# A change to a kernel

A Trainium2 kernel in raw Bass. Each change is traced through the code before it is run; then its result is given, and at the end why.

## The inputs

From the reference program:

~~~python
D_MODEL = 1024
BATCH = 1
SEQ = 512
DEPTH = 2
CHUNK = 64
N_META = 16
HEAD_DIM = 64
N_Q_HEADS = D_MODEL // HEAD_DIM
N_KV_HEADS = N_Q_HEADS // 4
GROUP = N_Q_HEADS // N_KV_HEADS
WINDOW = 128
WINDOW_CHUNKS = WINDOW // CHUNK
CONV_CH = D_MODEL
CONV_K = 31
D_FF = ((8 * D_MODEL // 3 + 127) // 128) * 128
Q_W = N_Q_HEADS * HEAD_DIM
KV_W = N_KV_HEADS * HEAD_DIM
P_IN = 2 * CONV_CH + Q_W + 2 * KV_W + 2 * D_MODEL
EPS = 1e-6
NEG = -1e30
kernel_name = "hybrid_conformer_swa_sink_meta"
_drawn_inputs = setup_inputs
def setup_inputs(seed: int = 0) -> dict:
    key = jax.random.key(seed)
    ks = jax.random.split(key, 24)
    nrm = lambda k, shape, s: jax.random.normal(k, shape, jnp.float32) * s
    gain = lambda k, shape: 1.0 + nrm(k, shape, 0.05)
    return {
        "x": nrm(ks[0], (BATCH, SEQ, D_MODEL), 1.0),
        "meta_tokens": nrm(ks[1], (N_META, D_MODEL), 1.0),
        "ffn1_norm": gain(ks[2], (DEPTH, D_MODEL)),
        "ffn1_w_in": nrm(ks[3], (DEPTH, D_MODEL, 2 * D_FF), D_MODEL ** -0.5),
        "ffn1_w_out": nrm(ks[4], (DEPTH, D_FF, D_MODEL), D_FF ** -0.5),
        "mix_norm": gain(ks[5], (DEPTH, D_MODEL)),
        "w_in": nrm(ks[6], (DEPTH, D_MODEL, P_IN), D_MODEL ** -0.5),
        "gate_bias": nrm(ks[7], (DEPTH, 2 * D_MODEL), 0.02),
        "conv_w": nrm(ks[8], (DEPTH, CONV_K, CONV_CH), CONV_K ** -0.5),
        "conv_b": nrm(ks[9], (DEPTH, CONV_CH), 0.02),
        "conv_ln_g": gain(ks[10], (DEPTH, CONV_CH)),
        "conv_ln_b": nrm(ks[11], (DEPTH, CONV_CH), 0.02),
        "conv_w_out": nrm(ks[12], (DEPTH, CONV_CH, D_MODEL), CONV_CH ** -0.5),
        "q_norm": gain(ks[13], (DEPTH, HEAD_DIM)),
        "k_norm": gain(ks[14], (DEPTH, HEAD_DIM)),
        "attn_sinks": nrm(ks[15], (DEPTH, N_Q_HEADS), 0.5),
        "attn_w_out": nrm(ks[16], (DEPTH, Q_W, D_MODEL), Q_W ** -0.5),
        "w_out": nrm(ks[17], (DEPTH, D_MODEL, D_MODEL), D_MODEL ** -0.5),
        "ffn2_norm": gain(ks[18], (DEPTH, D_MODEL)),
        "ffn2_w_in": nrm(ks[19], (DEPTH, D_MODEL, 2 * D_FF), D_MODEL ** -0.5),
        "ffn2_w_out": nrm(ks[20], (DEPTH, D_FF, D_MODEL), D_FF ** -0.5),
    }
def setup_inputs(seed=0):
    import zlib
    import numpy as np
    out = dict(_drawn_inputs(seed))
    spreads = {}
    factors = {'gate_bias': 8.0,
     'conv_b': 3.191,
     'conv_ln_b': 6.589,
     'q_norm': 8.0,
     'k_norm': 8.0,
     'attn_sinks': 8.0}
    for name, (base, spread) in spreads.items():
        noise = np.random.default_rng([zlib.crc32(name.encode()), seed]).standard_normal(out[name].shape)
        drawn = base * np.exp(spread * noise) if base else spread * noise
        out[name] = __import__('jax').numpy.asarray(drawn.astype(out[name].dtype))
    for name, factor in factors.items():
        out[name] = (out[name] * factor).astype(out[name].dtype)
    return out
~~~

## The kernel

This version passes the check below. Parts that the changes do not touch are left out, as marked.

~~~python
from contextlib import ExitStack
import concourse.bass as bass
from concourse import mybir
F32, F32R = mybir.dt.float32, mybir.dt.float32r
ACT = mybir.ActivationFunctionType
ALU = mybir.AluOpType
AX = mybir.AxisListType
P = 128
DEPTH, D, SEQ, META = 2, 1024, 512, 16
CHUNK, HD, CONV_K = 64, 64, 31
FF = 2816
NT = META + SEQ
NH = NT // 2
LAST = DEPTH - 1
KD, KF = D // P, FF // P
KB = KF // 2
NQ, NKV = D // HD, D // HD // 4
GROUPS = NKV
NCH = SEQ // CHUNK
PAD = CHUNK - META
WIN = 2 * CHUNK
NEG = -1e30
EPS = 1e-6
O_B, O_Q = D, 2 * D
O_K = O_Q + NQ * HD
O_V = O_K + NKV * HD
O_GA = O_V + NKV * HD
O_GB = O_GA + D
R_FFN1, R_MIX, R_FFN2, R_CB, R_LG, R_LB, R_GA, R_GB, R_CW = range(9)
ROWS = R_CW + CONV_K
TB_GATE, TB_CONV = R_GA * DEPTH, R_CW * DEPTH
A, B, GA, GB = "a", "b", "ga", "gb"
FILL = [
# ... lines 34 to 36 left out
    [(GA, 4), (GB, 4), (GA, 5), (GB, 5), (GA, 6), (GB, 6), (GA, 7), (GB, 7)],
]
CONSTS = 4
PAR, PAR_SINK = 16 * 10, 16 * 2
PRE = 2
GB_N = 11
TAPS = (9, 8, 7, 6, 7, 8, 3, 7, 4, 5, 8)
LATE = 9
U_SLOTS = 4
LN_SUMS = 2 * KD - 1
B_IN1, B_OUT1, B_MIX = 0, 2 * KF, 2 * KF + 2 * KD
B_ATT = B_MIX + GROUPS * GB_N
B_CONV, B_MO = B_ATT + KD, B_ATT + 2 * KD
B_IN2 = B_MO + KD
B_OUT2 = B_IN2 + 2 * KF
NBLK = B_OUT2 + 2 * KD
T_IN1, T_OUT1, T_MIX = 0, 2 * KF, 2 * KF + KD
T_ATT = T_MIX + GROUPS * GB_N
T_CONV, T_MO = T_ATT + KD, T_ATT + 2 * KD
T_IN2 = T_MO + KD
T_OUT2 = T_IN2 + 2 * KF
NOUT = T_OUT2 + KD
NPOS = 1 + NCH
SB = 3
NBAT = NPOS // SB
WK = WIN + META
NS = 2 * SB * WK
PW = max(NS, 3 * NT // 2)
MB = 2 * META
# ... lines 66 to 78 left out
ORDER = tap_order()
STEP_OF = {tap: n + 1 for n, tap in enumerate(ORDER)}
def tok0(pos):
    return 0 if pos == 0 else META + CHUNK * (pos - 1)
def npos(pos):
    return META if pos == 0 else CHUNK
def build(nc, x, meta_tokens, ffn1_norm, ffn1_w_in, ffn1_w_out, mix_norm, w_in, gate_bias, conv_w,
# ... lines 86 to 89 left out
    with ctx:
        def sb(name, shape, dt=F32, at=ctx):
            return at.enter_context(nc.sbuf_tensor(name, shape, dt))
        def sem(name):
            return ctx.enter_context(nc.semaphore(name))
        resid = sb("resid", [P, KD, NT])
        xh, xl = sb("xh", [P, KD, NT], F32R), sb("xl", [P, KD, NT], F32R)
        raw = sb("raw", [P, 2, KB, P])
        wh, wl = sb("wh", [P, 2, KB, P], F32R), sb("wl", [P, 2, KB, P], F32R)
# ... lines 99 to 114 left out
        eps1, eps64, halves = sb("eps1", [P, 1]), sb("eps64", [P, 1]), sb("halves", [P, 2])
# ... lines 116 to 126 left out
        ah, al = sb("ah", [P, KD, NT], F32R, mix), sb("al", [P, KD, NT], F32R, mix)
# ... lines 128 to 140 left out
        mh, ml = sb("mh", [P, KD, NT], F32R, mix), sb("ml", [P, KD, NT], F32R, mix)
        mix.close()
        done = ExitStack()
# ... lines 144 to 148 left out
        po = ctx.enter_context(nc.psum_tensor("po", [P, 4, 512], F32))
        pstat = ctx.enter_context(nc.psum_tensor("pstat", [P, 2, 512], F32))
        ptr = ctx.enter_context(nc.psum_tensor("ptr", [P, 512], F32))
        pov = ctx.enter_context(nc.psum_tensor("pov", [P, 512], F32))
# ... lines 153 to 155 left out
        def score_col(i, h):
            return (2 * i + h) // SB * 512 + (2 * i + h) % SB * WK
        def s_win(i):
            a, step = score_col(i, 0), score_col(i, 1) + META - score_col(i, 0)
            return sflat[:, a:a + 2 * step].rearrange("p (h n) -> p h n", h=2)[:, :, 0:WIN]
        def drops(l, which):
            return l == LAST and which == 2
        def first(post):
            return META if post else 0
        def bank(ps, post):
            return ps[:, 0:1, 0:SEQ] if post else ps[:, 0:2, 0:NH]
        def slot(s, post=False):
            return bank(po[:, 2 * s:2 * s + 2, :], post)
        def cols(ap, post=False):
            if post:
                return ap[:, META:].rearrange("p (h n) -> p h n", h=1)
            return two(ap)
        def pieces(post):
            return [(0, META, SEQ)] if post else [(h, h * NH, NH) for h in range(2)]
        def two(ap):
            return ap.rearrange("p (h n) -> p h n", h=2)
        def two1(ap):
            return ap.rearrange("p k (h n) -> p (k h) n", h=2)
        raw_in = [sem("raw_in0"), sem("raw_in1")]
        hi_done = sem("hi_done")
        lo_done = sem("lo_done")
        blk_used = sem("blk_used")
        out_taken = sem("out_taken")
        pre_in = sem("pre_in")
        par_in, sink_in = sem("par_in"), sem("sink_in")
        const_done, halves_done = sem("const_done"), sem("halves_done")
        pre_tr, pre_cp = sem("pre_tr"), sem("pre_cp")
# ... lines 188 to 208 left out
            sem(f"ln_{n}") for n in ("std", "r", "y", "silu", "hi", "lo"))
        mg_sum, mg_hi, mg_lo = (sem(f"mg_{n}") for n in ("sum", "hi", "lo"))
        fin_tr, fin_cp, fin_out = sem("fin_tr"), sem("fin_cp"), sem("fin_out")
        block = ctx.enter_context(nc.Block())
        def blk(l, n):
            return l * NBLK + n
        def tile(l, n):
            return l * NOUT + n
        def norm(l, which):
            return l * 3 + which
        def lead(l):
            return 1 if l == LAST else 0
        def place(l, g, pos):
            if l == LAST:
                return l * GROUPS * NPOS + g * (NPOS - 1) + pos - 1
            return (l * GROUPS + g) * NPOS + pos
        def o_from(l, b):
            return tok0(max(b * SB, lead(l)))
        def short(l, g, i):
            return l == LAST and (i < 2 or i > 2 and FILL[g][i - 3][0] in (GA, GB))
        @block.sync
        def _(sp):
            for i in range(4):
                sp.dma_start(xin[:, i, :], x[0, i * P:(i + 1) * P, :]).then_inc(pre_in, 16)
            sp.dma_start(xmeta[:, :], meta_tokens).then_inc(pre_in, 16)
            def load_block(l, n, s, halves):
                sp.wait_ge(lo_done, blk(l, n) + 1)
                for dst, src in halves:
                    sp.dma_start(dst, src).then_inc(raw_in[s], 16)
            def square(l, n, s, w, col, layer=None):
                src = rows(w)
                layer = l if layer is None else layer
                load_block(l, n, s, [
                    (raw[:, s, k:k + 4, :],
                     src[:, bass.ds(layer, 1), k:k + 4, bass.ds(col, P)].rearrange("p l k n -> p (l k) n"))
                    for k in (4, 0)])
            def ffn_pair(l, layer, n_in, w_i, t):
                square(l, n_in + 2 * t, 0, w_i, t * P, layer)
                square(l, n_in + 2 * t + 1, 1, w_i, t * P + FF, layer)
            def ffn_loads(l, n_in, n_out, w_i, w_o, start):
                with sp.Fori(start, KF) as t:
                    ffn_pair(l, l, n_in, w_i, t)
                src = rows(w_o)
                with sp.Fori(0, KD) as m:
                    for s in range(2):
                        load_block(l, n_out + 2 * m + s, s, [
                            (raw[:, s, a:b, :],
                             src[:, bass.ds(l, 1), s * KB + a:s * KB + b, bass.ds(m * P, P)]
                             .rearrange("p l k n -> p (l k) n"))
                            for a, b in ((0, 6), (6, KB))])
            ffn_pair(0, 0, B_IN1, ffn1_w_in, 0)
            for l in range(DEPTH):
                ffn_loads(l, B_IN1, B_OUT1, ffn1_w_in, ffn1_w_out, 1)
                src = rows(w_in)
                for g in range(GROUPS):
                    for i in range(GB_N):
                        n = B_MIX + g * GB_N + i
                        if i == 2:
                            load_block(l, n, n % 2, [
                                (raw[:, n % 2, 0:KD, a:a + HD],
                                 src[:, bass.ds(l, 1), :, c + HD * g:c + HD * g + HD]
                                 .rearrange("p l k n -> p (l k) n"))
                                for a, c in ((0, O_K), (HD, O_V))])
                        else:
                            if i < 2:
                                col = O_Q + (2 * g + i) * P
                            else:
                                kind, j = FILL[g][i - 3]
                                col = {A: 0, B: O_B, GA: O_GA, GB: O_GB}[kind] + j * P
                            square(l, n, n % 2, w_in, col)
                        if i == 7:
                            sp.wait_ge(kn_ready, l * GROUPS + g + 1)
                            sp.dma_start(kn[HD:P, 1, PAD:], kn[0:HD, 0, PAD:]).then_inc(kn_dup, 16)
                for n0, w in ((B_ATT, attn_w_out), (B_CONV, conv_w_out), (B_MO, w_out)):
                    with sp.Fori(0, KD // 2) as i:
                        for s in range(2):
                            square(l, n0 + 2 * i + s, s, w, i * 2 * P + s * P)
                ffn_loads(l, B_IN2, B_OUT2, ffn2_w_in, ffn2_w_out, 0)
                if l < LAST:
                    ffn_pair(l + 1, l + 1, B_IN1, ffn1_w_in, 0)
            for i in range(4):
                sp.wait_ge(fin_cp, i + 1)
                sp.dma_start(out[0, i * P:(i + 1) * P, :], yout[:, i, :]).then_inc(fin_out, 16)
            sp.wait_ge(fin_out, 64)
        @block.gpsimd
        def _(pool):
            nc.gpsimd.memset(eps64[:, :], HD * EPS).then_inc(lo_done, 2)
            nc.gpsimd.memset(ident[:, :], 0.0).then_inc(const_done, 1)
            nc.gpsimd.memset(ones[:, :], 1.0).then_inc(const_done, 1)
            nc.gpsimd.memset(eps1[:, :], EPS).then_inc(const_done, 1)
            pool.wait_ge(const_done, 3)
            nc.gpsimd.affine_select(out=ident[:, :], in_=ident[:, :], compare_op=ALU.not_equal, fill=1.0,
                                    base=0, pattern=[[-1, P]], channel_multiplier=1).then_inc(const_done, 1)
            def lo(l, n, s, k):
                pool.wait_ge(hi_done, blk(l, n) + 1)
                nc.gpsimd.tensor_tensor(wl[:, s, 0:k, :], raw[:, s, 0:k, :],
                                        wh[:, s, 0:k, :].bitcast(F32), ALU.subtract).then_inc(lo_done, 1)
            for l in range(DEPTH):
                for n0, count, k in ((B_IN1, 2 * KF, KD), (B_OUT1, 2 * KD, KB),
                                     (B_MIX, B_IN2 - B_MIX, KD),
                                     (B_IN2, 2 * KF, KD), (B_OUT2, 2 * KD, KB)):
                    with pool.Fori(0, count // 2) as i:
                        for s in range(2):
                            lo(l, n0 + 2 * i + s, s, k)
        @block.scalar
        def _(act):
            func = nc.scalar.activation
            for row, src in ((R_FFN1, ffn1_norm), (R_MIX, mix_norm), (R_FFN2, ffn2_norm),
# ... lines 317 to 327 left out
            def hi(l, half, s, k):
                pair = l * (NBLK // 2) + half
                act.wait_ge(raw_in[s], pair * 32 + 32)
                act.wait_ge(blk_used, pair * 2 + s + 1)
                func(wh[:, s, 0:k, :], raw[:, s, 0:k, :], ACT.Copy).then_inc(hi_done, 1)
            def x_parts(l, which, m, s, gain):
                act.wait_ge(acc_done, norm(l, which) * (KD + 2) + m + 1)
                t = first(drops(l, which))
                xm = resid[:, bass.ds(m, 1), t:].rearrange("p k n -> p (k n)")
                func(xh[:, bass.ds(m, 1), t:].rearrange("p k n -> p (k n)"), xm, ACT.Identity,
                     scale=gain).then_inc(x_hi, 1)
                func(sq_of(which)[:, s, t:], xm, ACT.Square).then_inc(x_sq, 1)
            def sq_of(which):
                return sq_m if which == 2 else sq_f[:, :, :]
            def gain_of(row, m):
                if row is None:
                    return gnext[:, bass.ds(m, 1)]
                return lp[:, bass.ds(m, 1), row:row + 1].rearrange("p a b -> p (a b)")
            def std(l, which):
                act.wait_ge(stat_ready, norm(l, which) + 1)
                post = drops(l, which)
                func(cols(t0[:, :], post), bank(pstat, post), ACT.Sqrt, bias=eps1[:, :], scale=1.0 / D)\
                    .then_inc(std_ready, 1)
            def ffn_in(l, half, f, n_in, t_in, which, nxt):
                a = first(drops(l, which))
                def step(t, begins, last):
                    def hi_s(s):
                        hi(l, nxt[0] // 2 if last else half + t + 1, s, nxt[1] if last else KD)
                    if begins:
                        std(l, which)
                    hi_s(0)
                    act.wait_ge(out_taken, tile(l, t_in) + 2 * t + 3)
                    func(t0[:, a:], t0[:, a:], ACT.Silu).then_inc(silu_done, 1)
                    hi_s(1)
                    act.wait_ge(out_taken, tile(l, t_in) + 2 * t + 4)
                    func(hh[:, bass.ds(t, 1), a:].rearrange("p k n -> p (k n)"), t1[:, a:], ACT.Copy)\
                        .then_inc(h_hi, 1)
                step(0, True, False)
                with act.Fori(1, KF - 1) as t:
                    step(t, False, False)
                step(KF - 1, False, True)
            def resid_out(l, half, t_out, which, row, nxt):
                lw, ww = (l, which) if which < 3 else (l + 1, 0)
                def step(i, last):
                    for j in range(2):
                        m = 2 * i + j
                        for s in range(2):
                            if last and j:
                                if nxt:
                                    hi(l, nxt[0] // 2, s, nxt[1])
                            else:
                                hi(l, half + m + 1, s, KB)
                        x_out(m, j)
                def x_out(m, j):
                    if lw == DEPTH:
                        return
                    act.wait_ge(out_taken, tile(l, t_out) + m + 3)
                    x_parts(lw, ww, m, j, gain_of(row, m))
# ... lines 386 to 393 left out
            def attn_exp(l, g, b, i):
                if b == 0 and i < lead(l):
                    return
                if i == (lead(l) if b == 0 else 0):
                    act.wait_ge(m_ready, (l * GROUPS + g) * NBAT + b + 1)
                for h in range(2):
                    scale, bias = qrms[:, b * SB + i, h:h + 1], negm[:, i, h:h + 1]
                    at = (2 * i + h) * WK
                    func(pw[:, (b + 1) % 2, at:at + WK], sflat[:, score_col(i, h):score_col(i, h) + WK],
                         ACT.Exp, scale=scale, bias=bias, accum_out=psum[:, i, h:h + 1])
                if i == SB - 1:
                    func(sexp[:, :, :], sdif[:, :, :], ACT.Exp).then_inc(exp_done, 1)
            def take_pt(l, g, pos):
                if pos < lead(l):
                    return
                n = place(l, g, pos)
                act.wait_ge(tr_ready, n + 1)
                act.wait_ge(pv_done, n + 1)
                if pos:
                    func(pt[:, :, :], ptr[:, 0:2 * P].rearrange("p (h n) -> p h n", h=2), ACT.Copy)
                func(ptm[:, :], ptr[0:MB, 2 * P:3 * P], ACT.Copy).then_inc(pt_ready, 1)
            def o_view(ap3, l, b):
                lo_, hi_ = o_from(l, b), tok0(b * SB + SB - 1) + CHUNK
                return ap3[:, :, lo_:hi_], pov[:, 0:384].rearrange("p (j n) -> p j n", j=2)[:, :, 0:hi_ - lo_]
            def take_o(l, g, b):
                act.wait_ge(pv_done, place(l, g, (b + 1) * SB) + 1)
                dst, src = o_view(ah[:, 2 * g:2 * g + 2, :], l, b)
                func(dst, src, ACT.Copy).then_inc(o_hi, 1)
            def head_std(l, g):
                act.wait_ge(qk_stat, l * GROUPS + g + 1)
                func(qstd[:, lead(l):, :], qss[:, lead(l):, :], ACT.Sqrt, bias=eps64[:, :]).then_inc(qstd_ready, 1)
                func(two(t0[0:HD, :]), pstat[0:HD, :, 0:NH], ACT.Sqrt, bias=eps1[0:HD, :],
                     scale=1.0 / HD).then_inc(kstd_ready, 1)
                func(vw[:, :, :], ptr[:, :].rearrange("p (c d) -> p c d", d=HD), ACT.Copy)
                func(vm[0:META, 0:HD], pov[0:META, 64:64 + HD], ACT.Copy)
                func(vm[:, HD:P], pov[0:MB, 128:128 + HD], ACT.Copy).then_inc(v_ready, 1)
            def fill_tanh(l, g, i):
                kind, j = FILL[g][i - 3]
                if kind == A:
                    return
                act.wait_ge(out_taken, tile(l, T_MIX) + g * GB_N + i + 3)
                if kind == B:
                    func(t1[:, :], t1[:, :], ACT.Tanh, scale=0.5).then_inc(tanh_done, 1)
                else:
                    buf, row = (ga, R_GA) if kind == GA else (gb, R_GB)
                    a = first(l == LAST)
                    func(buf[:, j, a:], buf[:, j, a:], ACT.Tanh, scale=0.5,
                         bias=lp[:, j, row:row + 1])
            def square_q(l, g, j):
                act.wait_ge(out_taken, tile(l, T_MIX) + g * GB_N + j + 3)
                a = first(l == LAST)
                func(qsq[:, a:, j], qb[:, a:, j], ACT.Square).then_inc(qsq_ready, 1)
            for l in range(DEPTH):
# ... lines 447 to 453 left out
                    def h(i):
                        n = B_MIX + g * GB_N + i + 2
                        hi(l, n // 2, n % 2, KD)
# ... lines 457 to 510 left out
                def block_hi(n):
                    hi(l, n // 2, n % 2, KD)
# ... lines 513 to 527 left out
                for k in range(KD):
# ... lines 529 to 531 left out
                    act.wait_ge(ln_silu, l * KD + k + 1)
                    func(xh[:, k, a:], cv[:, k, a:], ACT.Copy).then_inc(ln_hi, 1)
                    if k in (2, 6):
                        block_hi(B_ATT + (7 if k == 2 else 8))
                block_hi(B_ATT + 9)
                for m in range(KD):
                    block_hi(B_CONV + 2 + m)
                    act.wait_ge(mg_sum, l * KD + m + 1)
                    func(mh[:, m, a:], t1[:, a:], ACT.Copy).then_inc(mg_hi, 1)
                _, x_out = resid_out(l, 0, T_MO, 2, R_FFN2, None)
                with act.Fori(0, KD // 2) as i:
# ... lines 543 to 548 left out
                    step(i, False)
                step(KD // 2 - 1, True)
        @block.tensor
        def _(pe):
            mm, tr = nc.tensor.matmul, nc.tensor.transpose
            def products(l, n, s, out_slot, kt, mh_, ml_, begin=True, last=True, before=None, mid=None,
                         k0=0, done=True, post=False):
                pe.wait_ge(lo_done, blk(l, n) + 3)
                for k in range(k0, kt):
                    if before:
                        before(k)
                    if mid and k == (kt - 2 if before else kt // 2):
                        mid()
                    for w, v, end in ((wh, mh_, False), (wh, ml_, False), (wl, mh_, True)):
                        for h, t, width in pieces(post):
                            ins = mm(po[:, 2 * out_slot + h, 0:width], w[:, s, k, :],
                                     v[:, k, t:t + width],
                                     start=begin and k == 0 and w is wh and v is mh_,
                                     stop=last and k == kt - 1 and end, skip_group_check=True)
                if done:
                    ins.then_inc(blk_used, 1)
            def free(l, t):
                pe.wait_ge(out_taken, tile(l, t) + 1)
            def stat(l, which):
                acc = acc_m if which == 2 else acc_f[:, :]
                pe.wait_ge(acc_done, (norm(l, which) + 1) * (KD + 2))
                for h, t, width in pieces(drops(l, which)):
                    ins = mm(pstat[:, h, 0:width], ones[:, :], acc[:, t:t + width], start=True, stop=True)
                ins.then_inc(stat_ready, 1)
            def x_tile(l, which):
                return lambda k: pe.wait_ge(x_lo, norm(l, which) * KD + k + 1)
            def ffn_in(l, n_in, t_in, which):
                post = drops(l, which)
                def step(t, begins):
                    free(l, t_in + 2 * t)
                    products(l, n_in + 2 * t, 0, 0, KD, xh, xl, before=x_tile(l, which) if begins else None,
                             mid=(lambda: stat(l, which)) if begins else None, post=post)
                    free(l, t_in + 2 * t + 1)
                    products(l, n_in + 2 * t + 1, 1, 1, KD, xh, xl, post=post)
                step(0, True)
                with pe.Fori(1, KF) as t:
                    step(t, False)
            def ffn_out(l, f, n_out, t_out):
                post = drops(l, 2 * f)
                def step(i, begins):
                    for j in range(2):
                        free(l, t_out + 2 * i + j)
                        for s in range(2):
                            if begins and j == 0:
                                pe.wait_ge(h_lo, (l * 2 + f) * KF + KB * (s + 1))
                            products(l, n_out + 4 * i + 2 * j + s, s, j, KB,
                                     hh[:, s * KB:(s + 1) * KB, :], hl[:, s * KB:(s + 1) * KB, :],
                                     begin=s == 0, last=s == 1, post=post)
                step(0, True)
                with pe.Fori(1, KD // 2) as i:
                    step(i, False)
            pe.wait_ge(const_done, CONSTS)
            pe.wait_ge(halves_done, 4)
            tr(ptr[:, 0:P], ident[:, :], ident[:, :]).then_inc(blk_used, 2)
            mm(ptr[:, 0:1], ident[:, :], ones[:, 0:1], start=True, stop=True).then_inc(pv_done, 1)
            pe.wait_ge(par_in, PAR)
            nr = DEPTH * ROWS
            for k in range(KD):
                tr(pstat[:, k // 4, (k % 4) * nr:(k % 4 + 1) * nr], prow[:, k * P:(k + 1) * P],
                   ident[0:nr, 0:nr])
            tr(pov[0:HD, 0:2 * DEPTH], qkrow[:, :], ident[0:4, 0:4]).then_inc(pre_tr, 1)
            pe.wait_ge(pre_in, 80)
            for k in range(KD):
                s = k % 2
                if k >= 2:
                    pe.wait_ge(pre_cp, PRE + k - 1)
                for i in range(4):
                    tr(po[:, 2 * s, i * P:(i + 1) * P], xin[:, i, k * P:(k + 1) * P], ident[:, :])
                tr(po[:, 2 * s + 1, 0:META], xmeta[:, k * P:(k + 1) * P],
                   ident[0:META, 0:META]).then_inc(pre_tr, 1)
            pe.wait_ge(pre_cp, PRE + KD)
            def head_stats(l, g):
                pe.wait_ge(ksq_ready, l * GROUPS + g + 1)
                pe.wait_ge(qsq_ready, 2 * (l * GROUPS + g) + 2)
                pe.wait_ge(o_lo, (l * GROUPS + g) * NBAT + 1)
                for pos in range(lead(l), NPOS):
                    mm(qss[:, pos, :], qsq[:, tok0(pos):tok0(pos) + CHUNK, :].rearrange("p n j -> p (n j)"),
# ... lines 631 to 639 left out
            def scores(l, g, b):
                n = (l * GROUPS + g) * NBAT + b
                if b == 0:
                    pe.wait_ge(kn_dup, 16 * (l * GROUPS + g + 1))
                else:
                    pe.wait_ge(exp_done, n)
                for i in range(lead(l) if b == 0 else 0, SB):
                    pos = b * SB + i
# ... lines 648 to 666 left out
            def turn(l, g, pos):
                if pos < lead(l):
                    return
                n = place(l, g, pos)
                b, i = pos // SB, pos % SB
                pe.wait_ge(p_ready, (l * GROUPS + g) * NBAT + b + 1)
                pe.wait_ge(pt_ready, n + 1)
                if pos:
                    for h in range(2):
                        at = (2 * i + h) * WK + h * META
                        tr(ptr[:, h * P:(h + 1) * P], pw[:, (b + 1) % 2, at:at + WIN], ident[:, :])
                at = 2 * i * WK + WIN
                tr(ptr[0:MB, 2 * P:3 * P], pw[:, (b + 1) % 2, at:at + MB], ident[:, :])\
                    .then_inc(tr_ready, 1)
            def mix_values(l, g, pos):
# ... lines 682 to 684 left out
                b = pos // SB
                pe.wait_ge(pt_ready, n + 2)
                if pos == max(b * SB, lead(l)):
                    pe.wait_ge(o_lo, (l * GROUPS + g) * NBAT + b + 1)
                w, off = npos(pos), tok0(pos) - o_from(l, b)
                dst = pov[:, 0:384].rearrange("p (j n) -> p j n", j=2)[:, :, off:off + w]
# ... lines 691 to 695 left out
                mm(dst, vm[:, :], cut(ptm[:, :]), start=pos == 0, stop=True,
                   skip_group_check=True).then_inc(pv_done, 1)
            def mixer_in(l):
                for g in range(GROUPS):
                    T = lambda pos, gg=g: turn(l, gg, pos)
                    V = lambda pos, gg=g: mix_values(l, gg, pos)
                    S = lambda b, gg=g: scores(l, gg, b)
                    before = g - 1
                    def do(*steps):
                        return lambda: [f() for f in steps]
# ... lines 706 to 723 left out
            def attn_out_start(l):
                g = GROUPS - 1
                V = lambda pos: mix_values(l, g, pos)
                T = lambda pos: turn(l, g, pos)
                for m in range(2):
                    free(l, T_ATT + m)
                    products(l, B_ATT + m, m, m, KD - 2, ah, al, last=False, done=False, post=l == LAST,
                             mid=(lambda: (V(6), T(7))) if m == 0 else (lambda: V(8)))
                    if m == 0:
                        V(7)
                        T(8)
                pe.wait_ge(o_lo, (l + 1) * GROUPS * NBAT + 1)
                for m in range(2):
                    products(l, B_ATT + m, m, m, KD, ah, al, begin=False, k0=KD - 2, post=l == LAST)
            for l in range(DEPTH):
                post = l == LAST
                ffn_in(l, B_IN1, T_IN1, 0)
                ffn_out(l, 0, B_OUT1, T_OUT1)
                mixer_in(l)
                attn_out_start(l)
                def ln_sum(count, done):
                    pe.wait_ge(ln_acc, l * LN_SUMS + count)
                    for h, t, width in pieces(post):
                        ins = mm(pstat[:, h, 0:width], ones[:, :], acc_m[:, t:t + width],
                                 start=True, stop=True)
                    ins.then_inc(done, 1)
                ln_sum(KD - 1, ln_mu)
                for m in range(2, KD):
                    free(l, T_ATT + m)
                    products(l, B_ATT + m, m % 2, m % 2, KD, ah, al, post=post,
                             mid=(lambda: ln_sum(LN_SUMS, ln_var)) if m == 4 else None)
                for m in range(KD):
                    free(l, T_CONV + m)
                    products(l, B_CONV + m, m % 2, m % 2, KD, xh, xl, post=post,
                             before=(lambda k: pe.wait_ge(ln_lo, l * KD + k + 1)) if m == 0 else None)
                for m in range(KD):
                    free(l, T_MO + m)
                    products(l, B_MO + m, m % 2, m % 2, KD, mh, ml, post=post,
                             before=(lambda k: pe.wait_ge(mg_lo, l * KD + k + 1)) if m == 0 else None)
                ffn_in(l, B_IN2, T_IN2, 2)
                ffn_out(l, 1, B_OUT2, T_OUT2)
            pe.wait_ge(out_taken, DEPTH * NOUT + 2)
            for i in range(4):
                s = i % 2
                if i >= 2:
                    pe.wait_ge(fin_cp, i - 1)
                for k in range(KD):
                    ins = tr(po[:, 2 * s + k // 4, (k % 4) * P:(k % 4 + 1) * P],
# ... lines 772 to 774 left out
        def _(dve):
            tt, ts, stt = nc.vector.tensor_tensor, nc.vector.tensor_scalar, nc.vector.scalar_tensor_tensor
            flat = lambda ap: ap.rearrange("p k n -> p (k n)")
            def at(ap, m, t=0):
                return flat(ap[:, bass.ds(m, 1), t:])
# ... lines 780 to 791 left out
            def x_lo_part(l, which, m, s, gain):
                n = norm(l, which)
                sq, acc = (sq_m, acc_m) if which == 2 else (sq_f[:, :, :], acc_f[:, :])
                t = first(drops(l, which))
                dve.wait_ge(x_hi, n * KD + m + 1)
                stt(at(xl, m, t), at(resid, m, t), gain, at(xh, m, t).bitcast(F32),
                    ALU.mult, ALU.subtract).then_inc(x_lo, 1)
                dve.wait_ge(x_sq, n * KD + m + 1)
                dve.wait_ge(acc_done, n * (KD + 2) + m + 2)
                tt(acc[:, t:], acc[:, t:], sq[:, s, t:], ALU.add).then_inc(acc_done, 1)
            for k in range(KD + 1):
                if k < KD:
# ... lines 804 to 812 left out
            def ready(l, n):
                dve.wait_ge(blk_used, blk(l, n) + 3)
            def rms_of(l, which):
                dve.wait_ge(std_ready, norm(l, which) + 1)
                t = first(drops(l, which))
                nc.vector.reciprocal(rms[:, t:], t0[:, t:]).then_inc(rms_ready, 1)
            def ffn_in(l, f, n_in, t_in, which):
                rms_of(l, which)
                post = drops(l, which)
                a = first(post)
                def step(t):
                    n = (l * 2 + f) * KF + t
                    dve.wait_ge(rms_ready, norm(l, which) + 1)
                    ready(l, n_in + 2 * t)
                    tt(cols(t0[:, :], post), slot(0, post), cols(rms[:, :], post), ALU.mult).then_inc(out_taken, 1)
                    dve.wait_ge(silu_done, n + 1)
                    tt(t0[:, a:], t0[:, a:], rms[:, a:], ALU.mult).then_inc(sr_done, 1)
                    ready(l, n_in + 2 * t + 1)
                    dve.wait_ge(sr_done, n + 1)
                    tt(cols(t1[:, :], post), slot(1, post), cols(t0[:, :], post), ALU.mult).then_inc(out_taken, 1)
                    dve.wait_ge(h_hi, n + 1)
                    tt(at(hl, t, a), t1[:, a:], at(hh, t, a).bitcast(F32), ALU.subtract).then_inc(h_lo, 1)
                with dve.Fori(0, KF) as t:
                    step(t)
# ... lines 837 to 853 left out
            def taps(l, begin, last):
                a = first(l == LAST)
                for j, k in ORDER[begin:last]:
                    u = ub[:, j % U_SLOTS, k + a:k + NT]
                    w = lp[:, j, R_CW + k:R_CW + k + 1]
                    if k == 0:
                        dve.wait_ge(u_ready, l * KD + j + 1)
                        ts(cv[:, j, a:], u, w, lp[:, j, R_CB:R_CB + 1], ALU.mult, ALU.add).then_inc(conv_step, 1)
                    else:
                        dve.wait_ge(conv_step, l * KD * CONV_K + STEP_OF[j, k - 1])
                        stt(cv[:, j, a:], u, w, cv[:, j, a:], ALU.mult, ALU.add).then_inc(conv_step, 1)
# ... lines 865 to 882 left out
            def glu(l, g, i):
                if i < 3 or FILL[g][i - 3][0] != B:
                    return 0
                j = FILL[g][i - 3][1]
                dve.wait_ge(tanh_done, l * KD + j + 1)
                u = ub[:, j % U_SLOTS, CONV_K - 1:]
                stt(u, t1[:, :], 1.0, u, ALU.add, ALU.mult).then_inc(u_ready, 1)
                return 1
            def head_rms(l, g):
                n = l * GROUPS + g
                dve.wait_ge(qstd_ready, n + 1)
                nc.vector.reciprocal(qrms[:, :, :], qstd[:, :, :]).then_inc(qrms_ready, 1)
                dve.wait_ge(kstd_ready, n + 1)
                dve.wait_ge(qrms_ready, n + 1)
                ts(nqrms[:, :, :], qrms[:, :, :], -1.0, None, ALU.mult)
                nc.vector.reciprocal(t0[0:HD, :], t0[0:HD, :]).then_inc(krms_ready, 1)
                dve.wait_ge(krms_ready, n + 1)
                stt(kn[0:HD, 0, PAD:], kvp[0:HD, PAD:], lgkq[:, :], t0[0:HD, :], ALU.mult, ALU.mult)\
                    .then_inc(kn_ready, 1)
            MAX_STEPS, DEN_STEPS = 2, 2
            def row_max(l, g, b):
# ... lines 904 to 917 left out
                ns = lsink[:, g:g + 1, :].to_broadcast([P, SB, 2])
                tt(negm[:, :, :], negm[:, :, :], ns, ALU.min).then_inc(neg_step, 1)
                dve.wait_ge(neg_step, n + 1)
                tt(sdif[:, :, :], negm[:, :, :], ns, ALU.subtract).then_inc(m_ready, 1)
            def norm_p(l, g, b):
                n = (l * GROUPS + g) * NBAT + b
                dve.wait_ge(exp_done, n + 1)
                tt(rden[:, :, :], psum[:, :, :], sexp[:, :, :], ALU.add).then_inc(den_step, 1)
                dve.wait_ge(den_step, DEN_STEPS * n + 1)
                nc.vector.reciprocal(rden[:, :, :], rden[:, :, :]).then_inc(den_step, 1)
                dve.wait_ge(den_step, DEN_STEPS * n + 2)
                w = pw[:, (b + 1) % 2, 0:NS].rearrange("p (t k) -> p t k", k=WK)
                rd = rden[:, :, :].rearrange("p i (h o) -> p (i h) o", o=1)
                r = 2 * lead(l) if b == 0 else 0
                tt(w[:, r:, :], w[:, r:, :], rd[:, r:, :].to_broadcast([P, 2 * SB - r, WK]), ALU.mult)\
                    .then_inc(p_ready, 1)
            def o_lo_part(l, g, b):
                dve.wait_ge(o_hi, (l * GROUPS + g) * NBAT + b + 1)
                a, z = o_from(l, b), tok0(b * SB + SB - 1) + CHUNK
                src = pov[:, 0:384].rearrange("p (j n) -> p j n", j=2)[:, :, 0:z - a]
                js = slice(2 * g, 2 * g + 2)
                tt(al[:, js, a:z], src, ah[:, js, a:z].bitcast(F32), ALU.subtract).then_inc(o_lo, 1)
            for l in range(DEPTH):
                dve.wait_ge(x_sq, norm(l, 0) * KD + KD)
                dve.wait_ge(x_lo, norm(l, 0) * KD + KD)
                single = prm[:, :, 0:TB_GATE].rearrange("p k (r l) -> p k r l", l=DEPTH)
                nc.vector.tensor_copy(lp[:, :, 0:R_GA],
                                      single[:, :, :, bass.ds(l, 1)].rearrange("p k r o -> p k (r o)"))
                nc.vector.tensor_copy(lp[:, :, R_GA:R_CW], prm[:, :, bass.ds(l * 2 + TB_GATE, 2)])
# ... lines 947 to 955 left out
                ts(lsink[:, :, :], lsink[:, :, :], -1.0, None, ALU.mult)
                ts(lp[:, :, R_GA:R_GB + 1], lp[:, :, R_GA:R_GB + 1], 0.5, None, ALU.mult).then_inc(lay, 1)
                dve.wait_ge(lay, l + 1)
                ffn_in(l, 0, B_IN1, T_IN1, 0)
# ... lines 960 to 969 left out
                for g in range(GROUPS):
                    for i in range(GB_N):
# ... lines 972 to 984 left out
                            row_max(l, g, 2)
                        if i == 10:
                            o_lo_part(l, g, 1)
                        n = tap
                        while n < min(tap + TAPS[i], len(ORDER)) and ORDER[n][0] < inputs:
                            n += 1
                        taps(l, tap, n)
                        tap = n
                        inputs += glu(l, g, i)
                        if i == 6:
                            row_max(l, g, 1)
                        if i == 9:
                            norm_p(l, g, 2)
                post = l == LAST
                a = first(post)
                def take_att(m):
                    ready(l, B_ATT + m)
                    stt(cols(gb[:, m, :], post), cols(gb[:, m, :], post), 1.0, slot(m % 2, post), ALU.add, ALU.mult)\
                        .then_inc(out_taken, 1)
# ... lines 1004 to 1020 left out
                for k in range(KD + 1):
# ... lines 1022 to 1024 left out
                    if k:
# ... lines 1026 to 1028 left out
                        else:
                            dve.wait_ge(ln_acc, n + KD - 1 + k - 1)
                            tt(acc_m[:, a:], acc_m[:, a:], sq_m[:, (k - 1) % 2, a:], ALU.add).then_inc(ln_acc, 1)
                    if k == 4:
                        take_att(2)
# ... lines 1034 to 1038 left out
                for k in range(KD + 1):
                    if k < KD:
                        tt(cv[:, k, a:], cv[:, k, a:], rms[:, a:], ALU.mult).then_inc(ln_y, 1)
                    if k:
                        dve.wait_ge(ln_hi, l * KD + k)
# ... lines 1044 to 1066 left out
_INS = ["x", "meta_tokens", "ffn1_norm", "ffn1_w_in", "ffn1_w_out", "mix_norm", "w_in", "gate_bias",
        "conv_w", "conv_b", "conv_ln_g", "conv_ln_b", "conv_w_out", "q_norm", "k_norm", "attn_sinks",
        "attn_w_out", "w_out", "ffn2_norm", "ffn2_w_in", "ffn2_w_out"]
def kernel(**inputs):
# ... lines 1071 to 1075 left out
    for name in _INS:
        a = np.ascontiguousarray(inputs[name])
        arrays[f"in_{name}"] = a
        args.append(nc.dram_tensor(f"in_{name}", a.shape, mybir.dt.from_np(a.dtype), kind="ExternalInput").ap())
    out = nc.dram_tensor("out_0", (1, SEQ, D), F32, kind="ExternalOutput").ap()
# ... lines 1081 to 1084 left out
~~~

## The check

Each version is built for the chip and then run in the instruction-level simulator with its race detector on. The run must end, and the outputs must be finite and agree with the reference within bounds. A version can fail by a data race, a semaphore race, a deadlock, NaN or inf, wrong values, a read of memory that it has not written, or a refusal by the build. The simulator fills memory that was never written with NaN and refuses most reads of bytes that still belong to an earlier tile.

## Change 1, to the kernel above

~~~diff
--- before.py
+++ after.py
@@ -40,6 +40,7 @@
 PAR, PAR_SINK = 16 * 10, 16 * 2
 PRE = 2
 GB_N = 11
+LO_MIX = GROUPS * GB_N - 2
 TAPS = (9, 8, 7, 6, 7, 8, 3, 7, 4, 5, 8)
 LATE = 9
 U_SLOTS = 4
@@ -178,7 +179,7 @@
             return ap.rearrange("p k (h n) -> p (k h) n", h=2)
         raw_in = [sem("raw_in0"), sem("raw_in1")]
         hi_done = sem("hi_done")
-        lo_done = sem("lo_done")
+        lo_done, lo_mix = sem("lo_done"), sem("lo_mix")
         blk_used = sem("blk_used")
         out_taken = sem("out_taken")
         pre_in = sem("pre_in")
@@ -212,6 +213,11 @@
         block = ctx.enter_context(nc.Block())
         def blk(l, n):
             return l * NBLK + n
+        def wait_lo(eng, l, n, late):
+            if isinstance(n, int) and B_MIX + 2 <= n < B_ATT:
+                eng.wait_ge(lo_mix, l * LO_MIX + n - B_MIX - 1)
+            else:
+                eng.wait_ge(lo_done, blk(l, n) + 3 - LO_MIX * (l + late))
         def tile(l, n):
             return l * NOUT + n
         def norm(l, which):
@@ -231,23 +237,23 @@
             for i in range(4):
                 sp.dma_start(xin[:, i, :], x[0, i * P:(i + 1) * P, :]).then_inc(pre_in, 16)
             sp.dma_start(xmeta[:, :], meta_tokens).then_inc(pre_in, 16)
-            def load_block(l, n, s, halves):
-                sp.wait_ge(lo_done, blk(l, n) + 1)
+            def load_block(l, n, s, halves, late):
+                wait_lo(sp, l, n - 2, late)
                 for dst, src in halves:
                     sp.dma_start(dst, src).then_inc(raw_in[s], 16)
-            def square(l, n, s, w, col, layer=None):
+            def square(l, n, s, w, col, layer=None, late=False):
                 src = rows(w)
                 layer = l if layer is None else layer
                 load_block(l, n, s, [
                     (raw[:, s, k:k + 4, :],
                      src[:, bass.ds(layer, 1), k:k + 4, bass.ds(col, P)].rearrange("p l k n -> p (l k) n"))
-                    for k in (4, 0)])
-            def ffn_pair(l, layer, n_in, w_i, t):
-                square(l, n_in + 2 * t, 0, w_i, t * P, layer)
-                square(l, n_in + 2 * t + 1, 1, w_i, t * P + FF, layer)
-            def ffn_loads(l, n_in, n_out, w_i, w_o, start):
+                    for k in (4, 0)], late)
+            def ffn_pair(l, layer, n_in, w_i, t, late=False):
+                square(l, n_in + 2 * t, 0, w_i, t * P, layer, late)
+                square(l, n_in + 2 * t + 1, 1, w_i, t * P + FF, layer, late)
+            def ffn_loads(l, n_in, n_out, w_i, w_o, start, late=False):
                 with sp.Fori(start, KF) as t:
-                    ffn_pair(l, l, n_in, w_i, t)
+                    ffn_pair(l, l, n_in, w_i, t, late)
                 src = rows(w_o)
                 with sp.Fori(0, KD) as m:
                     for s in range(2):
@@ -255,7 +261,7 @@
                             (raw[:, s, a:b, :],
                              src[:, bass.ds(l, 1), s * KB + a:s * KB + b, bass.ds(m * P, P)]
                              .rearrange("p l k n -> p (l k) n"))
-                            for a, b in ((0, 6), (6, KB))])
+                            for a, b in ((0, 6), (6, KB))], late)
             ffn_pair(0, 0, B_IN1, ffn1_w_in, 0)
             for l in range(DEPTH):
                 ffn_loads(l, B_IN1, B_OUT1, ffn1_w_in, ffn1_w_out, 1)
@@ -268,7 +274,7 @@
                                 (raw[:, n % 2, 0:KD, a:a + HD],
                                  src[:, bass.ds(l, 1), :, c + HD * g:c + HD * g + HD]
                                  .rearrange("p l k n -> p (l k) n"))
-                                for a, c in ((0, O_K), (HD, O_V))])
+                                for a, c in ((0, O_K), (HD, O_V))], False)
                         else:
                             if i < 2:
                                 col = O_Q + (2 * g + i) * P
@@ -280,10 +286,13 @@
                             sp.wait_ge(kn_ready, l * GROUPS + g + 1)
                             sp.dma_start(kn[HD:P, 1, PAD:], kn[0:HD, 0, PAD:]).then_inc(kn_dup, 16)
                 for n0, w in ((B_ATT, attn_w_out), (B_CONV, conv_w_out), (B_MO, w_out)):
-                    with sp.Fori(0, KD // 2) as i:
+                    if n0 == B_ATT:
                         for s in range(2):
-                            square(l, n0 + 2 * i + s, s, w, i * 2 * P + s * P)
-                ffn_loads(l, B_IN2, B_OUT2, ffn2_w_in, ffn2_w_out, 0)
+                            square(l, n0 + s, s, w, s * P)
+                    with sp.Fori(n0 == B_ATT, KD // 2) as i:
+                        for s in range(2):
+                            square(l, n0 + 2 * i + s, s, w, i * 2 * P + s * P, late=True)
+                ffn_loads(l, B_IN2, B_OUT2, ffn2_w_in, ffn2_w_out, 0, True)
                 if l < LAST:
                     ffn_pair(l + 1, l + 1, B_IN1, ffn1_w_in, 0)
             for i in range(4):
@@ -305,7 +314,7 @@
                                         wh[:, s, 0:k, :].bitcast(F32), ALU.subtract).then_inc(lo_done, 1)
             for l in range(DEPTH):
                 for n0, count, k in ((B_IN1, 2 * KF, KD), (B_OUT1, 2 * KD, KB),
-                                     (B_MIX, B_IN2 - B_MIX, KD),
+                                     (B_MIX, 2, KD), (B_ATT, B_IN2 - B_ATT, KD),
                                      (B_IN2, 2 * KF, KD), (B_OUT2, 2 * KD, KB)):
                     with pool.Fori(0, count // 2) as i:
                         for s in range(2):
@@ -552,8 +561,8 @@
         def _(pe):
             mm, tr = nc.tensor.matmul, nc.tensor.transpose
             def products(l, n, s, out_slot, kt, mh_, ml_, begin=True, last=True, before=None, mid=None,
-                         k0=0, done=True, post=False):
-                pe.wait_ge(lo_done, blk(l, n) + 3)
+                         k0=0, done=True, post=False, late=False):
+                wait_lo(pe, l, n, late)
                 for k in range(k0, kt):
                     if before:
                         before(k)
@@ -582,9 +591,9 @@
                 def step(t, begins):
                     free(l, t_in + 2 * t)
                     products(l, n_in + 2 * t, 0, 0, KD, xh, xl, before=x_tile(l, which) if begins else None,
-                             mid=(lambda: stat(l, which)) if begins else None, post=post)
+                             mid=(lambda: stat(l, which)) if begins else None, post=post, late=which == 2)
                     free(l, t_in + 2 * t + 1)
-                    products(l, n_in + 2 * t + 1, 1, 1, KD, xh, xl, post=post)
+                    products(l, n_in + 2 * t + 1, 1, 1, KD, xh, xl, post=post, late=which == 2)
                 step(0, True)
                 with pe.Fori(1, KF) as t:
                     step(t, False)
@@ -598,7 +607,7 @@
                                 pe.wait_ge(h_lo, (l * 2 + f) * KF + KB * (s + 1))
                             products(l, n_out + 4 * i + 2 * j + s, s, j, KB,
                                      hh[:, s * KB:(s + 1) * KB, :], hl[:, s * KB:(s + 1) * KB, :],
-                                     begin=s == 0, last=s == 1, post=post)
+                                     begin=s == 0, last=s == 1, post=post, late=f == 1)
                 step(0, True)
                 with pe.Fori(1, KD // 2) as i:
                     step(i, False)
@@ -727,14 +736,14 @@
                 T = lambda pos: turn(l, g, pos)
                 for m in range(2):
                     free(l, T_ATT + m)
-                    products(l, B_ATT + m, m, m, KD - 2, ah, al, last=False, done=False, post=l == LAST,
+                    products(l, B_ATT + m, m, m, KD - 2, ah, al, last=False, done=False, late=True, post=l == LAST,
                              mid=(lambda: (V(6), T(7))) if m == 0 else (lambda: V(8)))
                     if m == 0:
                         V(7)
                         T(8)
                 pe.wait_ge(o_lo, (l + 1) * GROUPS * NBAT + 1)
                 for m in range(2):
-                    products(l, B_ATT + m, m, m, KD, ah, al, begin=False, k0=KD - 2, post=l == LAST)
+                    products(l, B_ATT + m, m, m, KD, ah, al, begin=False, k0=KD - 2, late=True, post=l == LAST)
             for l in range(DEPTH):
                 post = l == LAST
                 ffn_in(l, B_IN1, T_IN1, 0)
@@ -750,15 +759,15 @@
                 ln_sum(KD - 1, ln_mu)
                 for m in range(2, KD):
                     free(l, T_ATT + m)
-                    products(l, B_ATT + m, m % 2, m % 2, KD, ah, al, post=post,
+                    products(l, B_ATT + m, m % 2, m % 2, KD, ah, al, late=True, post=post,
                              mid=(lambda: ln_sum(LN_SUMS, ln_var)) if m == 4 else None)
                 for m in range(KD):
                     free(l, T_CONV + m)
-                    products(l, B_CONV + m, m % 2, m % 2, KD, xh, xl, post=post,
+                    products(l, B_CONV + m, m % 2, m % 2, KD, xh, xl, late=True, post=post,
                              before=(lambda k: pe.wait_ge(ln_lo, l * KD + k + 1)) if m == 0 else None)
                 for m in range(KD):
                     free(l, T_MO + m)
-                    products(l, B_MO + m, m % 2, m % 2, KD, mh, ml, post=post,
+                    products(l, B_MO + m, m % 2, m % 2, KD, mh, ml, late=True, post=post,
                              before=(lambda k: pe.wait_ge(mg_lo, l * KD + k + 1)) if m == 0 else None)
                 ffn_in(l, B_IN2, T_IN2, 2)
                 ffn_out(l, 1, B_OUT2, T_OUT2)
@@ -937,6 +946,11 @@
                 src = pov[:, 0:384].rearrange("p (j n) -> p j n", j=2)[:, :, 0:z - a]
                 js = slice(2 * g, 2 * g + 2)
                 tt(al[:, js, a:z], src, ah[:, js, a:z].bitcast(F32), ALU.subtract).then_inc(o_lo, 1)
+            def lo(l, n):
+                s = n % 2
+                dve.wait_ge(hi_done, blk(l, n) + 1)
+                tt(flat(wl[:, s, 0:KD, :]), flat(raw[:, s, 0:KD, :]), flat(wh[:, s, 0:KD, :]).bitcast(F32),
+                   ALU.subtract).then_inc(lo_mix, 1)
             for l in range(DEPTH):
                 dve.wait_ge(x_sq, norm(l, 0) * KD + KD)
                 dve.wait_ge(x_lo, norm(l, 0) * KD + KD)
@@ -988,7 +1002,11 @@
                         n = tap
                         while n < min(tap + TAPS[i], len(ORDER)) and ORDER[n][0] < inputs:
                             n += 1
-                        taps(l, tap, n)
+                        before = min(tap + 3, n)
+                        taps(l, tap, before)
+                        if g * GB_N + i + 2 < GROUPS * GB_N:
+                            lo(l, B_MIX + g * GB_N + i + 2)
+                        taps(l, before, n)
                         tap = n
                         inputs += glu(l, g, i)
                         if i == 6:
~~~

### Trace

1. Hunks in order:
- `LO_MIX = GROUPS * GB_N - 2` = 42.
- New semaphore `lo_mix`.
- `wait_lo` picks `lo_mix` or a shifted `lo_done` target.
- SP loads of `raw` wait for block n-2 through it, with `late` marking blocks past the mixer; the first attention pair is peeled.
- Pool's `lo` skips blocks `B_MIX+2` to `B_ATT-1`.
- PE `products` uses `wait_lo`, with `late=True` on later phases.
- DVE gets `lo`, which reads `raw`/`wh`, writes `wl` and increments `lo_mix`.
- The tap run is split around it.

2. Constants: KF=22, KB=11, KD=8, so B_OUT1=44, B_MIX=60, B_ATT=104, B_CONV=112, B_MO=120, B_IN2=128, B_OUT2=172, NBLK=188. Does DVE cover exactly what Pool drops? DVE runs for `g * GB_N + i + 2 < 44`, giving offsets 2 to 43, which is 42 blocks. Pool now does 44+16+2+24+44+16 = 146 blocks per layer, and 146+42 = 188. Pool's `(B_ATT, 24, KD)` has 12 trips, blocks 104 to 127. The counts close.

3. Are the `lo_done` targets exact? The `eps64` memset adds 2. Block 61 in layer 0 leaves 2+62 = 64, and the target is 61+3 = 64. Block 104 leaves 65; the late target is 107-42 = 65. Block 187 leaves 148; the target is 190-42 = 148. Layer 1 block 0 leaves 149; the target is 188+3-42 = 149. Layer 1 block 104 leaves 211; the target is 188+107-84 = 211. All exact.

4. Are the `lo_mix` targets exact? Block 62 gives 62-60-1 = 1, block 80 gives 19, and block 103 gives 42. Layer 1 block 62 gives 43. DVE increments in block order and is the only incrementer. Pool alone increments `lo_done`. No wait can be met by a mixture of engines.

5. SP boundaries.
- Block 60 waits for 58 on `lo_done` with target 61, as before.
- Blocks 62 and 63 wait for 60 and 61, which Pool handles.
- Block 64 waits for 62: `lo_mix` 1.
- Blocks 104 and 105 are peeled with Python integers, so n-2 = 102 and 103 select `lo_mix` 41 and 42.
- The loop then starts at `n0 == B_ATT`, that is True as 1: block 106 waits for 104, late, target 65.
- For B_CONV the start is 0: block 112 waits for 110, late, 110+3-42 = 71; Pool's count after 110 is 71.
- FFN2's first block waits for 126, late, correct.
- `ffn_pair(1, ...)` at t=0 has n-2 = -2, target 188-2+3-42 = 147, which is Pool's count after block 186. FFN1 of layer 1 uses `late=False` with l=1, also 42.
- The first call of all gives target 1, as before.

Here each loop-valued n given to `wait_lo` is not an integer and takes the `lo_done` branch; none of those loops targets blocks 62 to 103.

6. PE calls. FFN1 uses `late=False`; FFN2 uses `which == 2` and `f == 1`. Attention, conv and output projections are all late. `mixer_in` is partly left out; with the default `late=False`, blocks 60 and 61 take `lo_done` and integer blocks from 62 take `lo_mix`.

7. Can DVE write `wl[:, s]` while PE still reads block n-2? `hi` waits `blk_used` at pair*2+s+1. For block 62 that is 63, and the initial 2 plus blocks 0 to 60 makes 63. DVE then waits `hi_done` at 63, so PE has finished with that slot. The same chain orders Pool's write of block 60 before DVE's write of block 62, and DVE's write of 102 before Pool's write of 104. No race here.

8. Can `raw` or `wh` be overwritten under DVE's read? The DMA for n+2 waits `lo_mix` for n. The ACT write of `wh` for n+2 waits `blk_used` for n, which PE gives only after `wait_lo`. ACT waited `raw_in` at pair*32+32, both full DMAs, before `hi_done`, so DVE reads landed bytes. Completion increments carry each order.

9. Operand rules: both inputs are SBUF tensors on all 128 partitions, so they start in one quadrant. The output is F32R in SBUF, of the kind `xl` and `al` already receive from DVE. `flat` merges the 8 by 128 dims of each slice to 1024 on all three. The Trainium skill says two-SBUF-input DVE instructions may contend with GpSimd for a shared port; that is delay, not a cycle.

10. Does splitting the taps change anything? `taps(l, tap, before)` and `taps(l, before, n)` cover the same ordered range. `conv_step` targets come from `STEP_OF`, and `lo` does not touch `conv_step`. If n equals tap, both are empty or short. No value changes.

11. Can DVE's new place in the chain make a cycle? At step i it waits for `hi` of block i+2. ACT needs `raw_in` for i+2 and `blk_used` for i. PE finishing block i needs `lo` of i, issued two steps earlier (at i=2, during step 0). The bare chain advances. Blocks 60 and 61 come from Pool and start it.

12. SP has an extra stop: at i=7 it waits `kn_ready` before loading block 8. DVE at step 6 needs block 8 in `lo` before its `row_max(l, g, 1)`. Is `kn_ready` earlier? `row_max` 1 needs scores 1, which wait `exp_done` of batch 0, hence `m_ready` from `row_max` 0, hence scores 0 and `kn_dup`, hence `head_rms`. The printed tail after `lo` holds only `row_max` 1 and `norm_p` 2, so `row_max` 0 and `head_rms` stand before `lo` of step 6. This closes.

13. ACT side: `fill_tanh(i)` waits `out_taken` for i, which does not depend on `lo` of i+2. `glu` waits `tanh_done` after `lo`, and tanh needs nothing later from DVE. A cycle would need ACT to run `attn_exp` for batch 1 before `h(6)`, since `m_ready` for it now follows `lo` of block 8. It could also arise if DVE, before `lo` of i+2, waited for PE work inside block i+2. Those placements are left out in the ACT loop, the DVE loop and `mixer_in`; nothing printed shows either.

14. `norm_p` 2 follows `lo` at i=9; that `lo` needs only `h(9)`. Of its consumers, positions 7 and 8 are handled by PE in the next group or in `attn_out_start`, where group 3 has no `lo` at i=9 or 10. This fits.

15. Weighing: every count, boundary and reuse chain closes exactly. The riskiest new access is DVE's write to `wl[:, s, 0:KD, :]`, closed by `dve.wait_ge(hi_done, blk(l, n) + 1)` through `blk_used`. The remaining risk is a wait cycle through the unprinted placements of ACT and PE steps. The forecast is a pass, with deadlock the main alternative.

Verdict before the run: it passes the check (chance of passing: 78 in 100).

### Result

The version passed the check. It also gave the right result on a Trainium2 chip.

## Why change 1 passed

A near version failed with a semaphore race:

~~~text
SemaphoreRace: DVE (I-12982) increments semaphore 103:lo_done from 64 to 65 and is not ordered after SP (I-143)'s wait for it >= 64, which can be met by Pool (I-914) (incremented it to 64) and also by this update: on hardware the wait may pass after either.
~~~

From that version to this one (the hunks that bear on the fault; 10 others are left out):

~~~diff
--- before.py
+++ after.py
@@ -179,5 +180,5 @@
         raw_in = [sem("raw_in0"), sem("raw_in1")]
         hi_done = sem("hi_done")
-        lo_done = sem("lo_done")
+        lo_done, lo_mix = sem("lo_done"), sem("lo_mix")
         blk_used = sem("blk_used")
         out_taken = sem("out_taken")
@@ -213,4 +214,9 @@
         def blk(l, n):
             return l * NBLK + n
+        def wait_lo(eng, l, n, late):
+            if isinstance(n, int) and B_MIX + 2 <= n < B_ATT:
+                eng.wait_ge(lo_mix, l * LO_MIX + n - B_MIX - 1)
+            else:
+                eng.wait_ge(lo_done, blk(l, n) + 3 - LO_MIX * (l + late))
         def tile(l, n):
             return l * NOUT + n
@@ -232,9 +238,9 @@
                 sp.dma_start(xin[:, i, :], x[0, i * P:(i + 1) * P, :]).then_inc(pre_in, 16)
             sp.dma_start(xmeta[:, :], meta_tokens).then_inc(pre_in, 16)
-            def load_block(l, n, s, halves):
-                sp.wait_ge(lo_done, blk(l, n) + 1)
+            def load_block(l, n, s, halves, late):
+                wait_lo(sp, l, n - 2, late)
                 for dst, src in halves:
                     sp.dma_start(dst, src).then_inc(raw_in[s], 16)
-            def square(l, n, s, w, col, layer=None):
+            def square(l, n, s, w, col, layer=None, late=False):
                 src = rows(w)
                 layer = l if layer is None else layer
@@ -308,6 +317,4 @@
                                      (B_MIX, 2, KD), (B_ATT, B_IN2 - B_ATT, KD),
                                      (B_IN2, 2 * KF, KD), (B_OUT2, 2 * KD, KB)):
-                    if n0 == B_ATT:
-                        pool.wait_ge(lo_done, blk(l, B_ATT) + 2)
                     with pool.Fori(0, count // 2) as i:
                         for s in range(2):
@@ -555,6 +562,6 @@
             mm, tr = nc.tensor.matmul, nc.tensor.transpose
             def products(l, n, s, out_slot, kt, mh_, ml_, begin=True, last=True, before=None, mid=None,
-                         k0=0, done=True, post=False):
-                pe.wait_ge(lo_done, blk(l, n) + 3)
+                         k0=0, done=True, post=False, late=False):
+                wait_lo(pe, l, n, late)
                 for k in range(k0, kt):
                     if before:
@@ -944,5 +951,5 @@
                 dve.wait_ge(hi_done, blk(l, n) + 1)
                 tt(flat(wl[:, s, 0:KD, :]), flat(raw[:, s, 0:KD, :]), flat(wh[:, s, 0:KD, :]).bitcast(F32),
-                   ALU.subtract).then_inc(lo_done, 1)
+                   ALU.subtract).then_inc(lo_mix, 1)
             for l in range(DEPTH):
                 dve.wait_ge(x_sq, norm(l, 0) * KD + KD)
~~~

The easiest place to break was the handover of "low half done" from Pool to DVE after block 61. In the near version both engines incremented `lo_done`. SP's load of block 63 waited at `blk(l, n) + 1` = 64, meant as the memset's 2 plus Pool's blocks 0 to 61.

DVE's `lo` of block 62 waits for `hi_done` at 63, which needs `blk_used` only through block 60. Nothing puts it after Pool's block 61. Its increment could therefore supply the 64th count, and SP could overwrite `raw` slot 1 while Pool still had to read it. The message names this pair: Pool takes the count to 64, DVE takes it to 65, and SP waits for 64. The only handover wait in the near version, `pool.wait_ge(lo_done, blk(l, B_ATT) + 2)`, guards the return to Pool at a count of 106, not this one.

Here DVE increments `lo_mix` and Pool alone increments `lo_done`. `wait_lo` chooses by block and subtracts 42 for each mixer already passed: block 61 needs 64 and block 104 needs 65, both Pool's exact totals. The rule, from the message, is that a wait must not be reachable by an increment that is ordered neither after it nor after the increments it counts.

The trace in hindsight. The forecast was right. Step 4 decided it: "Pool alone increments `lo_done`", with one incrementer on `lo_mix` too. Steps 2, 3 and 5 recount exactly: 42 + 146 = 188, and targets 64, 65, 148, 149 and 211. Step 4 states the separation without showing the hazard it removes: `lo` of block 62 may finish before Pool's block 61. Steps 13 and 14 rested on left-out placements of ACT, DVE and PE work; the completed simulator and chip runs settle that those placements form no deadlock.

To carry over. When part of a counted stream of work moves to a second engine, check at each handover whether the new engine's increment can meet a wait meant for the old one, and recount every later target if the counter is split.
